# A change to a kernel

A Trainium2 kernel in raw Bass. Each change is traced through the code before it is run; then its result is given, and at the end why.

## The inputs

From the reference program:

~~~python
D_MODEL = 1024
BATCH = 1
SEQ = 256
DEPTH = 1
N_META = 16
NORM_EPS = 1e-6
HG_HEADS = 8
HG_DK = D_MODEL // HG_HEADS
HG_DV = D_MODEL // HG_HEADS
HG_WIDTH = HG_HEADS * HG_DK
HG_CHUNK = 16
MLA_HEADS = 8
QK_NOPE = 128
QK_ROPE = 64
V_HEAD = 128
Q_LORA = 256
KV_LORA = 256
ROPE_THETA = 10000.0
ATTN_BLOCK = 128
FFN_HIDDEN = ((8 * D_MODEL + 3 * 256 - 1) // (3 * 256)) * 256
IN_SIZES = (HG_WIDTH, HG_WIDTH, HG_WIDTH, HG_WIDTH,
            Q_LORA, KV_LORA, QK_ROPE,
            D_MODEL, D_MODEL)
IN_COLS = sum(IN_SIZES)
DEPTH_2 = 2
D_MIX = D_MODEL
D_CONV = D_MIX // 2
CONV_WIDTH = 31
N_HEADS = 8
HEAD_DIM = 64
D_ATTN = N_HEADS * HEAD_DIM
N_IDX_HEADS = 8
IDX_DIM = 64
TOPK_MAX = 256
Q_BLOCK = 64
POS_BLOCK = 128
LN_EPS = 1e-5
IDX_SCALE = IDX_DIM ** -0.5
IDX_W_SCALE = N_IDX_HEADS ** -0.5
DEEPNORM_ALPHA = (2.0 * DEPTH_2) ** 0.25
DEEPNORM_BETA = (8.0 * DEPTH_2) ** -0.25
D_IN = sum(IN_SIZES_2)
_drawn_inputs = setup_inputs
def setup_inputs(seed=0):
    out = dict(first_inputs(seed))
    for name, value in second_inputs(seed + 1).items():
        if name != "x":
            out[name + "_2"] = value
    return out
def setup_inputs(seed=0):
    import zlib
    import numpy as np
    out = dict(_drawn_inputs(seed))
    spreads = {}
    factors = {'b_gate': 6.228,
     'lb_logits': 2.87,
     'q_a_norm_g': 4.014,
     'kv_a_norm_g': 3.595,
     'ffn_post_g': 2.691,
     'conv_b_2': 8.0,
     'conv_ln_g_2': 8.0,
     'conv_ln_b_2': 8.0,
     'post_ln_g_2': 3.706,
     'post_ln_b_2': 4.009}
    for name, (base, spread) in spreads.items():
        noise = np.random.default_rng([zlib.crc32(name.encode()), seed]).standard_normal(out[name].shape)
        drawn = base * np.exp(spread * noise) if base else spread * noise
        out[name] = __import__('jax').numpy.asarray(drawn.astype(out[name].dtype))
    for name, factor in factors.items():
        out[name] = (out[name] * factor).astype(out[name].dtype)
    return out
~~~

## The kernel

This version passes the check below. Parts that the changes do not touch are left out, as marked.

~~~python
from contextlib import ExitStack
import numpy as np
import concourse.bass as bass
from concourse import mybir
F32 = mybir.dt.float32
F32R = mybir.dt.float32r
U32 = mybir.dt.uint32
ALU = mybir.AluOpType
ACT = mybir.ActivationFunctionType
P = 128
META = 16
SEQ = 256
L = META + SEQ
D = 1024
DC = D // P
HEADS = 8
# ... lines 17 to 21 left out
NOPE, ROPE, VDIM = 128, 64, 128
# ... lines 23 to 32 left out
HD = 64
# ... lines 34 to 40 left out
KEY_CHUNKS = [(0, 128), (128, 128), (256, 16)]
# ... lines 42 to 51 left out
        at, n = CONST[name]
# ... lines 53 to 111 left out
MLA_N = 2 * HEADS
# ... lines 113 to 140 left out
ORDER = [("start", 0)]
# ... lines 142 to 168 left out
CHUNK = {c: i for i, c in enumerate(ORDER)}
SLOT, USE, PREV = {}, {}, {}
_uses, _last = [0] * SLOTS, [None] * SLOTS
for _i, (_it, _dmas) in enumerate(STREAM):
# ... lines 173 to 179 left out
BANK = [_g % 2 for _g in range(len(ORDER))]
for _h in range(HEADS):
    BANK[CHUNK["vT", _h]], BANK[CHUNK["kT", _h]] = 2 + _h % 4, 2 + _h % 2
    BANK[CHUNK["S", _h]], BANK[CHUNK["o", _h]] = 4 + _h % 2, 6 + _h % 2
PS_AT = [0] * len(ORDER)
FFI_BANKS = (0, 1, 3, 4, 5, 6)
for _c in range(DC):
    BANK[CHUNK[part("mix", _c)]] = 4 + _c % 4
    PS_AT[CHUNK[part("mix", _c)]] = _c // 4 * SEQ
    BANK[CHUNK["ffo", _c]] = 4 + _c % 4
    PS_AT[CHUNK["ffo", _c]] = _c // 4 * SEQ
for _l in range(DEPTH2):
    BANK[CHUNK[part(f"L{_l}a", 0)]] = 3
for _c in range(4 * FFN_ITEMS):
    BANK[CHUNK[part("ffi", _c)]] = FFI_BANKS[_c % len(FFI_BANKS)]
BEFORE = [max([_p for _p in range(_g) if BANK[_p] == BANK[_g]], default=None) for _g in range(len(ORDER))]
OUT, _outs = [], dict(chunk_out=0, gated=0, h_mid=0, h_ready=0, state=0)
# ... lines 197 to 205 left out
MLA_USED = dict(wqb0=("wqb", 9), wqb1=("wqb", 11), wkvb0=("wkvb", 12), wkvb1=("wkvb", 13))
def bass_blocks(nc, a, out):
    ctx = ExitStack()
    with ctx:
# ... lines 210 to 212 left out
        def sem(name):
            if name not in sems:
                sems[name] = ctx.enter_context(nc.semaphore(name))
            return sems[name]
        ring = sb("ring", [P, SLOTS, ITEM_N])
        w_hi, w_lo = sb("w_hi", [P, PAIRS, PIECE_N], F32R), sb("w_lo", [P, PAIRS, PIECE_N], F32R)
# ... lines 219 to 249 left out
        PS = ctx.enter_context(nc.psum_tensor("PS", [P, 8, 512], F32))
# ... lines 251 to 253 left out
        ident, rotm, cosT, sinT = cst("ident"), cst("rot"), cst("cos"), cst("sin")
# ... lines 255 to 257 left out
        lb, oml = small[:, 8:16], small[:, 16:24]
        lb_e0, lb_e1, lb_m = small[:, 24:32], small[:, 32:40], small[:, 40:48]
        z = Zone(zoneA)
        hq, hk, hf, hi = z(HEADS, L), z(HEADS, L), z(HEADS, L), z(HEADS, L)
        hg = z(HEADS, SEQ)
        scoresT = Zone(zoneA, 3 * HEADS * L)(HEADS * 2, P)
# ... lines 264 to 273 stand in the diff
        z = Zone(zoneB)
        tree = z(HEADS * L)
        v_tok, v_meta = z(2, HEADS * P), z(HEADS * P)
        S1, S2 = z(HEADS, P), z(HEADS, P)
        kT_tok, kT_meta = z(HEADS, P), z(HEADS, P)
# ... lines 279 to 302 left out
        v2 = z(3, HEADS * HD)
        szc, sza = z(CC, L), z(CC, L)
        o_tok = Zone(zoneB, z.at)(2, HEADS * HD)
# ... lines 306 to 315 left out
        z_sq = Zone(zoneB, 4 * L + 3 * HEADS * HD)(DC, L)
# ... lines 317 to 329 left out
        def piece_views(i):
            name, m = PIECES[i]
            width, row, col, rows, n = pieces(name)[m]
            src = slot(name)[:, row * width:(row + rows) * width].rearrange("p (k n) -> p k n", n=width)[:, :, col:col + n]
# ... lines 334 to 339 left out
        Q_TILES = [(META, P, META + P), (META + P, P, L)]
# ... lines 341 to 348 left out
        def _(sp):
# ... lines 350 to 353 left out
            def free(name):
                before = PREV[name]
                if before in MLA_USED:
                    sp.wait_ge(sem("chunk_done"), CHUNK[MLA_USED[before]] + 1)
                elif before is not None:
                    sp.wait_ge(sem("w_lo"), SPLIT[before, len(pieces(before)) - 1] + 1)
# ... lines 360 to 382 left out
            load_twice("kpe", w_in, ROPE, 4 * D + 512)
# ... lines 384 to 416 left out
        def _(pe):
            mm = nc.tensor.matmul
# ... lines 419 to 422 left out
            def done(ins):
                ins.then_inc(sem("chunk_done"), 1)
# ... lines 425 to 432 left out
                pe.wait_ge(sem("w_lo"), i + 1)
# ... lines 434 to 454 left out
            def chunks_together(names, x, t0, ready, tail=2):
# ... lines 456 to 458 left out
                for name, m in names:
# ... lines 460 to 463 left out
                    sides.append((PS[:, BANK[g], 0:n], hi_w, lo_w))
# ... lines 465 to 481 left out
            def norm_step(tag, c, count, bank, n, dim=D, first=0):
                pe.wait_ge(sem(f"sq_{tag}"), first + c + 1)
                mm(PS[:, bank, 0:n], mean_of(dim), sq[:, (first + c) % 2, 0:n], start=(c == 0),
# ... lines 485 to 488 left out
            def linear_norm(tag, chunks, n):
# ... lines 490 to 492 left out
                mm(PS[:, 2, 0:n], mean_of(D), nrm[:, 0, 0:n], start=True, stop=False)
                pe.wait_ge(sem(f"sq_{tag}"), DC)
                mm(PS[:, 2, 0:n], mean_of(D), sq[:, (DC - 1) % 2, 0:n], start=False, stop=True)\
# ... lines 496 to 499 left out
            done(nc.tensor.transpose(PS[:, 0, 0:N_VEC], vec_rows[0:N_VEC, 0, :], ident[0:N_VEC, 0:N_VEC]))
            pe.wait_ge(sem("x_nrm"), 3)
            for c in range(DC):
# ... lines 503 to 505 left out
                nc.tensor.transpose(b[:, 0:META], x_nrm[0:META, 2, c * P:(c + 1) * P], ident[0:META, 0:META])
                for t in range(2):
                    last = nc.tensor.transpose(b[:, META + t * P:META + (t + 1) * P],
                                               x_nrm[:, t, c * P:(c + 1) * P], ident)
# ... lines 510 to 513 left out
            chunk("kpe", 0, X)
            def turn_x(c):
                g = CHUNK["start", 1 + c]
                bank_free(g)
                b = PS[:, BANK[g], :]
                nc.tensor.transpose(b[:, 0:META], m_tok[0:META, 0, c * P:(c + 1) * P], ident[0:META, 0:META])
                for t in range(2):
                    last_ = nc.tensor.transpose(b[:, META + t * P:META + (t + 1) * P],
                                                x_tok[:, t, c * P:(c + 1) * P], ident)
# ... lines 523 to 529 left out
            for l in range(DEPTH2):
                g = CHUNK["start", DC + 1 + l]
                bank_free(g)
                done(nc.tensor.transpose(PS[:, BANK[g], 0:TAPS * CC], vec_rows[0:TAPS * CC, 1 + l, :],
                                         ident[0:TAPS * CC, 0:TAPS * CC]))
            g = CHUNK["start", DC + 3]
            bank_free(g)
            for c in range(DC):
                last = nc.tensor.transpose(PS[:, BANK[g], c * META:(c + 1) * META],
                                           m_tok[0:META, 1, c * P:(c + 1) * P], ident[0:META, 0:META])
# ... lines 540 to 546 left out
            for hp in range(HEADS // 2):
                g = CHUNK["wqb", HEADS + hp]
                bank_free(g)
                for half in range(2):
                    h = 2 * hp + half
                    for i in range(2):
                        last = mm(PS[half * 64:half * 64 + 64, BANK[g], 0:SEQ], wq[h // 4][:, i, h % 4, NOPE:NOPE + ROPE],
                                  c_nrm[:, i, META:L], start=(i == 0), stop=(i == 1))
                done(last)
            def rope(tag, i, src, bank):
                if i >= 2:
                    pe.wait_ge(sem(f"{tag}_roped"), i - 1)
                rows, n = src.shape
                mm(PS[0:rows, bank + i % 2, 0:n], rotm[0:rows, 0:rows], src, start=True, stop=True)\
                    .then_inc(sem(f"{tag}_rope"), 1)
            wkv = [slot(f"wkvb{i}").rearrange("p (k h c) -> p k h c", k=2, h=4) for i in range(2)]
            for h in range(HEADS):
# ... lines 564 to 567 left out
                if h >= 3:
                    out_of_psum(pe, "wqb", 11)
                    rope("mla", h - 3, qpe[:, h - 3, :] if h < 7 else kpe[:, :], 6)
            for x, (t0, n) in enumerate(KEY_CHUNKS):
                for half in range(2):
                    linear(CHUNK["wkvb", HEADS + 2 * x + half], lambda i: c_nrm[:, 2 + i, t0:t0 + n],
                           lambda i: wkv[half][:, i, :, NOPE:NOPE + VDIM], 4 * VDIM, k=2, rows=n)
            def attention_step(i, tag, steps, s_mm, o_mm, p_buf, pt_buf, probs, lag, o_banks):
# ... lines 576 to 578 left out
                        pe.wait_ge(sem(f"{tag}_masked"), i - 1)
                    s_mm(steps[i], PS[:, 2 + i % 2, :]).then_inc(sem(f"{tag}_scores"), 1)
                j = i - lag
                if 0 <= j < n:
                    h, q0, nq, nk = steps[j]
# ... lines 584 to 594 stand in the diff
                    h, q0, nq, nk = steps[j]
# ... lines 596 to 614 stand in the diff
                if s < MLA_N:
                    chunk(*part("hg", HEADS + s), X)
                else:
                    chunk(*part("gate", s - MLA_N), X, META)
            for h in range(HEADS):
# ... lines 620 to 623 left out
                b = PS[:, BANK[g], :]
                for t in range(2):
                    nc.tensor.transpose(b[:, t * P:(t + 1) * P], hi[:, h, META + t * P:META + (t + 1) * P], ident)
                done(nc.tensor.transpose(b[0:META, 2 * P:3 * P], hi[:, h, 0:META], ident))
            out_of_psum(pe, "vT", HEADS - 1)
            for lv in range(LEVELS + 1):
                for half in range(2):
                    pe.wait_ge(sem("level_ready"), 2 * lv + half + 1)
                    for b in range(2):
                        if lv:
                            pe.wait_ge(sem("level_masked"), 4 * (lv - 1) + 2 * half + b + 1)
                        for j in range(4):
                            h, t = divmod(8 * half + 4 * b + j, 2)
                            tok = slice(META + t * P, META + (t + 1) * P)
                            last = mm(PS[:, 2 + 2 * half + b, j * P:(j + 1) * P], hk[:, h, tok], hq[:, h, tok],
# ... lines 639 to 642 left out
            for h in range(HEADS):
                g = CHUNK["kT", h]
                bank_free(g)
                nc.tensor.transpose(PS[:, BANK[g], 0:P], hk[:, h, META:META + P], ident)
                done(nc.tensor.transpose(PS[0:META, BANK[g], P:2 * P], hk[:, h, 0:META], ident))
                if h % 2:
                    chunk(*part("hg", 28 + h // 2), X, META)
                    for i in (h - 1, h):
# ... lines 651 to 658 stand in the diff
                pe.wait_ge(sem("sq_hg"), 2 * pair + 2)
                pe.wait_ge(sem("state"), HEADS)
                mm(PS[:, 2 + pair, :], mean_of(P), o_sq[:, 2 * pair:2 * pair + 2, :].rearrange("p a b -> p (a b)"),
                   start=True, stop=True).then_inc(sem("sum_hg"), 1)
            pe.wait_ge(sem("mla_o_out"), MLA_N)
            for h in range(HEADS):
# ... lines 665 to 667 left out
                for t in range(2):
                    b = PS[:, BANK[g], t * P:(t + 1) * P]
                    mm(b, v_tok[:, t, h * P:(h + 1) * P], scoresT[:, 2 * h + t, :], start=True, stop=False)
                    last = mm(b, (S1, S2)[t][:, h, :], hq[:, h, META + t * P:META + (t + 1) * P], start=False, stop=True)
                done(last)
                if h == 3:
                    head_sums(0)
                    head_sums(1)
                    chunks_together([part("mlo", 0), part("mlo", 1)], X, META, x_ready("mla"))
# ... lines 677 to 690 left out
            mm(PS[:, 2, 0:SEQ], mean_of(D), nrm[:, 1, 0:SEQ], start=True, stop=False)
            pe.wait_ge(sem("sq_fpre"), DC)
            mm(PS[:, 2, 0:SEQ], mean_of(D), f_sq[:, DC - 1, :], start=False, stop=True).then_inc(sem("sum_fpre"), 1)
            for c in range(3, 4 * FFN_ITEMS):
                chunk(*part("ffi", c), X, META)
            def ffo_chunk(c):
# ... lines 697 to 701 left out
                for q in range(4):
# ... lines 703 to 705 left out
                    for i in range(hi_w.shape[1]):
# ... lines 707 to 709 left out
                        last = three(PS[:, BANK[g], PS_AT[g]:PS_AT[g] + SEQ], hi_w[:, i, :], lo_w[:, i, :], hid_hi[:, k, :], hid_lo[:, k, :],
# ... lines 711 to 715 left out
            for l in range(DEPTH2):
# ... lines 717 to 723 left out
                for m in range(5):
                    chunk(*part(f"{T}qi", m) if m < 4 else part(f"{T}q", 0), X, q_from)
                    out_of_psum(pe, *part(f"{T}qi", m - 1) if m else (f"{T}kw", 0))
                    rope("i", 5 * l + m, qiT[:, m - 1, q_from:L] if m else kiT[0:HD, :], 4)
                    if m == 0:
                        g = CHUNK[f"{T}kw", 1]
                        bank_free(g)
                        for t in range(2):
                            last = nc.tensor.transpose(PS[:, BANK[g], 8 * t:8 * t + 8],
                                                       kiT[HD:HD + HEADS, META + t * P:META + (t + 1) * P],
                                                       ident[HD:HD + HEADS, HD:HD + HEADS])
# ... lines 735 to 740 left out
                for s in range(16):
                    t, h = divmod(s, HEADS)
                    q0, nq, nk = Q_TILES[t]
                    if s >= 2:
                        pe.wait_ge(sem("relu"), 16 * l + s - 1)
                    mm(PS[:, 2 + s % 2, 0:nk], qir[:, h // 2, q0:q0 + nq], kir[:, h % 2, 0:nk], start=True, stop=True)\
# ... lines 747 to 750 left out
                for i, (n, m) in enumerate(ROPE_FILL):
# ... lines 752 to 755 left out
                    rope("q", 8 * l + i, q2[:, i, q_from:L] if i < 4 else k2[:, i - 4, :], 4)
                out_of_psum(pe, *part(f"{T}v", 3))
                for x, (t0, n) in enumerate(KEY_CHUNKS):
                    g = CHUNK[f"{T}vt", x]
                    bank_free(g)
                    for c in range(4):
                        last = nc.tensor.transpose(PS[0:n, BANK[g], c * P:(c + 1) * P], vT2[:, c, t0:t0 + n], ident)
                    done(last)
                def dsa_attention(i):
                    A = f"{T}att"
                    if i < DSA_N[l]:
                        t, h, _, q0, nk = dsa_step(i)
                        if i >= 2:
                            pe.wait_ge(sem(f"{A}_masked"), i - 1)
                        b = PS[:, 2 + i % 2, 0:nk]
                        if i < DSA_TILES:
                            last = mm(b, q2r[:, h // 2, q0:q0 + P], k2r[:, h, 0:nk], start=True, stop=True)
                        else:
                            pe.wait_ge(sem("meta_q"), HEADS)
                            for h in range(HEADS):
                                last = mm(b, meta_q[:, h // 2, :], k2r[:, h, 0:META], start=(h == 0), stop=(h == HEADS - 1))
                        last.then_inc(sem(f"{A}_scores"), 1)
                    j = i - DSA_LAG
                    if 0 <= j < DSA_N[l]:
                        t, h, width, _, _ = dsa_step(j)
# ... lines 781 to 784 left out
                        if j >= 2:
                            pe.wait_ge(sem(f"{A}_pt_out"), j - 1)
                        p, b = at2_p[:, j % (DSA_LAG + 1), :], PS[:, 4 + j % 2, :]
                        if j < DSA_TILES:
                            for k0 in range(0, width, P):
                                last = nc.tensor.transpose(b[:, k0:k0 + P], p[:, k0:k0 + P], ident)
                        else:
                            last = nc.tensor.transpose(b[0:META, 0:P], p[:, 0:META], ident)
                        last.then_inc(sem(f"{A}_pt"), 1)
                    j = i - DSA_LAG - 1
                    if 0 <= j < DSA_TILES:
                        t, h, width, _, _ = dsa_step(j)
                        pe.wait_ge(sem(f"{A}_pt_out"), j + 1)
                        if j == HEADS:
                            pe.wait_ge(sem("att_o_out"), 2 * l + 1)
                        for k0 in range(0, width, P):
                            last = mm(PS[:, 6, h * HD:(h + 1) * HD], at2_pt[:, j % 2, k0:k0 + P],
                                      v2[:, k0 // P, h * HD:(h + 1) * HD], start=(k0 == 0), stop=(k0 == width - P))
# ... lines 803 to 806 left out
                for s in range(DSA_N[l] + DSA_LAG + 1):
                    dsa_attention(s)
                    if s == CLN_STEP[l]:
                        pe.wait_ge(sem("acc_out"), 2 * l + 2)
                        pe.wait_ge(sem("first_taps"), CC)
                        for c in range(CC):
                            last = mm(PS[:, 7, 0:n_q], mean_of(CONV_C), acc[:, c, q_from:L], start=(c == 0),
                                      stop=(c == CC - 1))
                        last.then_inc(sem(f"{T}cln_mean"), 1)
                    if s == CLN_STEP[l] + 3:
                        for c in range(CC):
                            pe.wait_ge(sem(f"sq_{T}cln"), c + 1)
                            last = mm(PS[:, 7, 0:n_q], mean_of(CONV_C), cln_sq[:, c, 0:n_q], start=(c == 0),
# ... lines 820 to 826 left out
                for c in range(4):
                    if l == 0:
                        for h in (2 * c, 2 * c + 1):
                            r = slice(h % 2 * HD, h % 2 * HD + HD)
                            mm(PS[r, TURN_BANKS[c], 0:META], v2[0:META, 0, h * HD:(h + 1) * HD],
                               meta_pt[0:META, h * META:(h + 1) * META], start=True, stop=True)
                    for t in range(2):
                        last = nc.tensor.transpose(PS[:, TURN_BANKS[c], META + t * P:META + (t + 1) * P],
                                                   o_tok[:, t, c * P:(c + 1) * P], ident)
# ... lines 836 to 838 left out
                mm(PS[:, 2, 0:L - q_from], mean_of(P), zT[:, 0, q_from:L], start=True, stop=True).then_inc(sem("pln_sum"), 1)
# ... lines 840 to 842 left out
                for z, name, bank in ((nrm[:, 0, 0:n], "p6", 5), (nrm[:, 1, 0:n], "q6", 6)):
                    pe.wait_ge(sem("pln_z"), pln(l, name))
                    mm(PS[:, bank, 0:n], mean_of(D), z, start=True, stop=False)
                pe.wait_ge(sem("pln_z"), pln(l, "z7"))
                mm(PS[:, 5, 0:n], mean_of(D), zT[:, DC - 1, q_from:L], start=False, stop=True).then_inc(sem("pln_sum"), 1)
                pe.wait_ge(sem("pln_sq"), DC * l + DC)
                mm(PS[:, 6, 0:n], mean_of(D), z_sq[:, DC - 1, q_from:L], start=False, stop=True).then_inc(sem("pln_sum"), 1)
            for half in range(2):
                pe.wait_ge(sem("h_post"), DC * (DEPTH2 - 1) + 4 * half + 4)
                for t in range(2):
                    g = CHUNK["out", 2 * half + t]
                    bank_free(g)
                    for c in range(4):
                        last = nc.tensor.transpose(PS[:, BANK[g], c * P:(c + 1) * P],
                                                   hT[:, 4 * half + c, META + t * P:META + (t + 1) * P], ident)
                    done(last)
        @block.gpsimd
        def _(pool):
# ... lines 861 to 866 left out
                    pool.wait_ge(sem("w_hi"), i - PAIRS + 1)
                sub(lo_w, src, hi_w, ALU.subtract).then_inc(sem("w_lo"), 1)
            def lo_items(first, last):
                for i in range(SPLIT[first, 0], SPLIT[last, len(pieces(last)) - 1] + 1):
                    lo_piece(i)
# ... lines 872 to 874 left out
            def first_taps(l, c):
# ... lines 876 to 884 left out
                for i, half in enumerate(FIRST_TREE):
                    pool.wait_ge(sem("first_tap"), (len(FIRST_TREE) + 1) * c + i + 1)
                    sub(taps[:, :, 0:half], taps[:, :, 0:half], taps[:, :, n - half:n], ALU.add)\
                        .then_inc(sem("first_tap"), 1)
                    n -= half
                pool.wait_ge(sem("first_tap"), (len(FIRST_TREE) + 1) * (c + 1))
# ... lines 891 to 898 stand in the diff
            for h in range(HEADS):
                if h < 6 and h % 2 == 0:
                    lo_piece(SPLIT["hgo0", 0] + h // 2)
                lo_x("hg", h, y_lo[:, h, :], y_hg[:, h, :], y_hi[:, h, :])
            lo_piece(SPLIT["hgo1", 1])
            lo_items("hgo2", "hgo3")
# ... lines 905 to 908 left out
            lo_items("mix1", "ffi1")
# ... lines 910 to 917 left out
            for j in range(0, FC, 2):
                if j + 3 < FC:
                    lo_items(f"ffi{j + 2}", f"ffi{j + 3}")
                else:
                    lo_items("ffo0", "ffo1")
                for i in (j, j + 1):
                    lo_x("hid", i, hid_lo[:, i, :], hid[:, i % 4, :], hid_hi[:, i, :])
            lo_items("ffo2", "L0a0")
            for l in range(DEPTH2):
# ... lines 927 to 934 left out
                if l == 0:
                    lo_items(f"{T}g1", f"{T}za0")
                    for c in range(CC):
                        first_taps(l, c)
                    lo_items(f"{T}za1", f"{T}wo0")
                else:
                    lo_items(f"{T}g1", f"{T}wo0")
# ... lines 942 to 945 left out
                lo_items(f"{T}wo2", f"L{l + 1}a0" if l + 1 < DEPTH2 else f"{T}wo3")
        @block.scalar
        def _(act):
            af = nc.scalar.activation
            def take(name, m, dst, f=ACT.Copy, rows=P, c0=0, n=L, view=None, count=True, ahead=True, **kw):
                g = CHUNK[name, m]
                act.wait_ge(sem("chunk_done"), g + 1)
                src = PS[0:rows, BANK[g], PS_AT[g] + c0:PS_AT[g] + c0 + n]
# ... lines 954 to 958 left out
            def round_after(name, m):
                g = CHUNK[name, m]
                act.wait_ge(sem("chunk_done"), g + 1)
                round_piece(ENDS[g] + PAIRS)
            def round_piece(i):
                if i < len(PIECES):
                    src, hi_w, _ = piece_views(i)
                    w_ready(act, PIECES[i][0])
                    af(hi_w, src, ACT.Copy).then_inc(sem("w_hi"), 1)
# ... lines 968 to 970 left out
            def split(tag, c, dst, src, ready):
                act.wait_ge(*ready)
                af(dst, src, ACT.Copy).then_inc(sem(f"hi_{tag}"), 1)
# ... lines 974 to 999 left out
            af(x_nrm[:, 0, :], x_tok[:, 0, :], ACT.Copy, scale=x_rs[:, 0:1]).then_inc(sem("x_nrm"), 1)
            take("start", 0, cols[:, 0:N_VEC], n=N_VEC)
            out_of_psum(act, "start", 0)
            for c in range(DC):
                act.wait_ge(sem("x_turned"), c + 1)
                af(x_hi[:, c, :], PS[:, 4 + c % 4, 0:L], ACT.Copy, scale=vec("mix_pre_g", c)).then_inc(sem("hi_pre"), 1)
# ... lines 1006 to 1011 left out
            take("kpe", 0, kpe)
# ... lines 1013 to 1030 left out
            for h in range(HEADS):
                take("wqb", h, qn[:, h, :], n=SEQ)
            for i in range(4):
                take("wqb", HEADS + i, qpe[:, i, :], n=SEQ)
            for h in range(HEADS):
                take("wkvb", h, kn[:, h, :])
                if h == 0:
                    out_of_psum(act, *part("hg", HEADS - 1))
                af(hq[:, h, :], hq[:, h, :], ACT.Silu).then_inc(sem("q_silu"), 1)
# ... lines 1040 to 1045 stand in the diff
                round_piece(SPLIT[part("hg", c)])
            def attention_step(i, tag, steps, s_buf, p_buf, pt_buf, r_buf, o_of, lag, late):
                n = len(steps)
                def exp():
                    h, q0, nq, nk = steps[i]
                    act.wait_ge(sem(f"{tag}_masked"), i + 1)
                    if i > lag:
                        act.wait_ge(sem(f"{tag}_pt"), i - lag)
                    af(p_buf[0:nq, i % (lag + 1), 0:nk], s_buf[0:nq, i % 2, 0:nk], ACT.Exp, scale=-1.0,
                       bias=r_buf[0:nq, i % 8, 0:1], accum_out=r_buf[0:nq, i % 8, 1:2])\
                        .then_inc(sem(f"{tag}_exp"), 1)
                if i < n and not late:
                    exp()
                j = i - lag
                if 0 <= j < n:
                    h, q0, nq, nk = steps[j]
# ... lines 1062 to 1074 stand in the diff
                    act.wait_ge(sem(f"{tag}_o"), j + 1)
                    dst = o_of(h, q0, nq)
                    if late:
                        act.wait_ge(sem(f"{tag}_inv"), j + 1)
                        af(dst, PS[0:nq, 6, 0:HD], ACT.Copy, scale=r_buf[0:nq, j % 8, 1:2])\
                            .then_inc(sem(f"{tag}_o_out"), 1)
                    else:
                        af(dst, PS[:, 6 + j % 2, 0:nq], ACT.Copy).then_inc(sem(f"{tag}_o_out"), 1)
                if i < n and late:
                    exp()
                if i < n and not late:
                    h, q0, nq, nk = steps[i]
                    act.wait_ge(sem(f"{tag}_inv"), i + 1)
                    af(p_buf[0:nq, i % (lag + 1), 0:nk], p_buf[0:nq, i % (lag + 1), 0:nk], ACT.Copy,
                       scale=r_buf[0:nq, i % 8, 1:2]).then_inc(sem(f"{tag}_probs"), 1)
            def take_gate(c):
                take(*part("gate", c), gates[:, c, :], ACT.Sigmoid, n=SEQ, bias=vec("b_gate", c))
            for s in range(MLA_N + 2):
                attention_step(s, "mla", MLA_STEPS, att_s, att_p, att_pt, att_r,
                               lambda h, q0, nq: o_mla[:, h, q0 - META:q0 - META + nq], lag=1, late=False)
                if s < MLA_N:
                    take(*part("hg", HEADS + s), (hf if s < HEADS else hi)[:, s % HEADS, :])
                else:
                    take_gate(s - MLA_N)
            out_of_psum(act, *part("hg", 2 * HEADS - 1))
            for half in range(2):
                af(flat["f"][:, 1088 * half:1088 * half + 1088], flat["f"][:, 1088 * half:1088 * half + 1088],
# ... lines 1102 to 1107 stand in the diff
                take("vT", h, v_tok[:, :, h * P:(h + 1) * P], n=2 * P,
                     view=lambda s: s.rearrange("p (t n) -> p t n", t=2), count=False)
                take("vT", h, v_meta[0:META, h * P:(h + 1) * P], rows=META, c0=2 * P, n=P)
            def take_hg(c):
                take(*part("hg", 24 + c), hg[:, c, :], ACT.Silu, n=SEQ)
# ... lines 1113 to 1116 left out
            for h in range(HEADS):
                take("kT", h, kT_tok[:, h, :], n=P, count=False)
                take("kT", h, kT_meta[0:META, h, :], rows=META, c0=P, n=P)
                if h % 2:
                    take_hg(4 + h // 2)
            for h in range(HEADS):
                act.wait_ge(sem("mla_o_out"), 2 * h + 2)
                af(x_hi[:, h, META:L], o_mla[:, h, :], ACT.Copy).then_inc(sem("hi_mla"), 1)
            warm(ACT.Sqrt)
            for h in range(HEADS):
                g = CHUNK["o", h]
                act.wait_ge(sem("chunk_done"), g + 1)
                af(o_sq[:, h, :], PS[:, BANK[g], 0:SEQ], ACT.Square).then_inc(sem("sq_hg"), 1)
# ... lines 1130 to 1144 left out
            for c in range(DC):
                g = CHUNK[part("mix", c)]
                squares("post", c, PS[:, BANK[g], PS_AT[g]:PS_AT[g] + SEQ],
                        lambda: act.wait_ge(sem("chunk_done"), g + 1), SEQ, added=True)
                round_piece(ENDS[g] + PAIRS)
            std("post", DC - 1, 2, eps_rms, nrm[:, 0, 0:SEQ])
            for c in range(DC):
                act.wait_ge(sem("h_mid"), c + 1)
                if c % 2:
                    af(u_t[:, c // 2, 0:SEQ], hT[:, c, META:L], ACT.Copy, scale=vec("ffn_pre_g", c))
                af(x_hi[:, c, META:L], hT[:, c, META:L], ACT.Copy, scale=vec("ffn_pre_g", c)).then_inc(sem("hi_fpre"), 1)
# ... lines 1156 to 1170 left out
            for c in range(DC):
# ... lines 1172 to 1175 left out
                squares("fpost", c, PS[:, BANK[g], PS_AT[g]:PS_AT[g] + SEQ],
                        lambda: act.wait_ge(sem("chunk_done"), g + 1), SEQ, added=True)
# ... lines 1178 to 1181 left out
            for l in range(DEPTH2):
# ... lines 1183 to 1185 left out
                def take_acc(pair):
                    act.wait_ge(sem(f"{T}tap"), 2 * TAPS * (pair + 1))
                    af(acc[:, 2 * pair:2 * pair + 2, META:L], PS[:, 6 + pair, :].rearrange("p (c t) -> p c t", c=2),
                       ACT.Copy).then_inc(sem("acc_out"), 1)
# ... lines 1190 to 1194 left out
                take(f"{T}kw", 0, kiT[0:HD + HEADS, :], rows=HD + HEADS)
                take(*part(f"{T}qi", 0), qiT[:, 0, q_from:L], n=n_q)
                take(f"{T}kw", 1, idx_w, n=16, view=lambda s: s.rearrange("p (t n) -> p t n", t=2), scale=IDX_W_SCALE)
                for i in range(1, 4):
                    take(*part(f"{T}qi", i), qiT[:, i, q_from:L], n=n_q)
                    if i == 1:
                        act.wait_ge(sem("i_roped"), 5 * l + 1)
                        act.wait_ge(sem("pads"), l + 1)
                        act.dma_start(kir[HD:P, 1, :], kir[0:HD, 0, :]).then_inc(sem("ki_twin"), 16)
                def take_proj(n, m):
                    dst = dict(q=q2[:, m, q_from:L], k=k2[:, m, :], v=vT2[:, m, :], zc=szc[:, m, q_from:L],
# ... lines 1206 to 1209 left out
                for s in range(16):
                    t, h = divmod(s, HEADS)
                    nk = Q_TILES[t][2]
# ... lines 1213 to 1215 left out
                    af(relu[:, s % 2, 0:nk], PS[:, 2 + s % 2, 0:nk], ACT.Relu, scale=IDX_SCALE)\
# ... lines 1217 to 1221 left out
                for i, (n, m) in enumerate(ROPE_FILL):
# ... lines 1223 to 1231 left out
                def dsa_attention(i):
                    A = f"{T}att"
                    j = i - DSA_LAG
                    if 0 <= j < DSA_N[l]:
                        width = dsa_step(j)[2]
                        act.wait_ge(sem(f"{A}_pt"), j + 1)
                        if j >= DSA_TILES:
                            af(meta_pt[0:META, :], PS[0:META, 4 + j % 2, 0:P], ACT.Copy).then_inc(sem(f"{A}_pt_out"), 1)
                        else:
                            if j >= 2:
                                act.wait_ge(sem(f"{A}_o"), j - 1)
                            af(at2_pt[:, j % 2, 0:width], PS[:, 4 + j % 2, 0:width], ACT.Copy).then_inc(sem(f"{A}_pt_out"), 1)
                    if i < DSA_N[l]:
                        nk = dsa_step(i)[4]
# ... lines 1246 to 1250 left out
                for s in range(DSA_N[l] + DSA_LAG + 1):
# ... lines 1252 to 1260 left out
                    for n, m in z_chunks(l, s):
                        last = (n, m) == ("za", 3)
                        take(*part(f"{T}{n}", m), (szc if n == "zc" else sza)[:, m, q_from:L],
                             ACT.Silu if last else ACT.Copy, n=n_q, ahead=not last)
# ... lines 1265 to 1272 left out
                act.wait_ge(sem("chunk_done"), CHUNK[f"{T}za1", 1] + 1)
# ... lines 1274 to 1287 left out
                for c in range(DC):
                    act.wait_ge(sem("pln_z"), pln(l, f"b{c}"))
                    affine = dict(scale=1.0, bias=vec("post_ln_b_2", 8 * l + c))
# ... lines 1291 to 1297 left out
        def _(dve):
# ... lines 1299 to 1304 left out
            for i, dim in enumerate(MEANS):
# ... lines 1306 to 1357 left out
            def rope(tag, i, src, dsts, t0, n, ta, bank):
                rows = src.shape[0]
                rot_, cos_ = PS[0:rows, bank + i % 2, 0:n], ta[0:rows, i % 2, 0:n]
                v.tensor_tensor(cos_, src, cosT[0:rows, t0:t0 + n], ALU.mult)
                dve.wait_ge(sem(f"{tag}_rope"), i + 1)
                v.tensor_tensor(rot_, rot_, sinT[0:rows, t0:t0 + n], ALU.mult).then_inc(sem(f"{tag}_rope_out"), 1)
                dve.wait_ge(sem(f"{tag}_rope_out"), i + 1)
                at = 0
                for dst in dsts:
                    r = slice(at, at + dst.shape[0])
                    ins = v.tensor_tensor(dst, ta[r, i % 2, 0:n], PS[r, bank + i % 2, 0:n], ALU.add)
                    at += dst.shape[0]
                ins.then_inc(sem(f"{tag}_roped"), 1)
# ... lines 1371 to 1378 stand in the diff
                    dve.wait_ge(sem(f"{tag}_scores"), i + 1)
                    if i >= 2:
                        dve.wait_ge(sem(f"{tag}_exp"), i - 1)
                    v.tensor_tensor_reduce(out=s_buf[0:nq, i % 2, 0:nk], in0=PS[0:nq, 2 + i % 2, 0:nk],
                                           in1=mask_of(q0, nq, nk), scale=-scale, scalar=BIG,
                                           op0=ALU.add, op1=ALU.min,
                                           accum_out=r_buf[0:nq, i % 8, 0:1]).then_inc(sem(f"{tag}_masked"), 1)
                j = i - lag
                if 0 <= j < len(steps):
                    nq = steps[j][2]
                    dve.wait_ge(sem(f"{tag}_exp"), j + 1)
                    v.reciprocal(r_buf[0:nq, j % 8, 1:2], r_buf[0:nq, j % 8, 1:2]).then_inc(sem(f"{tag}_inv"), 1)
            def forget(h):
                v.tensor_scalar(hf[:, h, :], hf[:, h, :], oml[:, h:h + 1], lb[:, h:h + 1], ALU.mult, ALU.add)\
# ... lines 1393 to 1398 stand in the diff
                for h in range(4 * half, 4 * half + 4):
                    forget(h)
                dve.wait_ge(sem("f_ready"), 4 * half + 4)
                s = slice(1088 * half, 1088 * half + 1088)
                v.tensor_scalar(flat["k"][:, s], flat["f"][:, s], -1.0, 1.0, ALU.mult, ALU.add)\
                    .then_inc(sem("level_ready"), 1)
            dve.wait_ge(sem("mla_o"), MLA_N)
# ... lines 1406 to 1416 left out
            for lv in range(LEVELS + 1):
                for half in range(2):
# ... lines 1419 to 1428 left out
                    hs = slice(4 * half, 4 * half + 4)
# ... lines 1430 to 1460 left out
            for h in range(HEADS):
                g = CHUNK["S", h]
                dve.wait_ge(sem("chunk_done"), g + 1)
                link(v.tensor_copy(S1[:, h, :], PS[:, BANK[g], 0:P]))
                v.scalar_tensor_tensor(out=S2[:, h, :], in0=S1[:, h, :], scalar=t128[:, h, 0:1],
                                       in1=PS[:, BANK[g], P:2 * P], op0=ALU.mult, op1=ALU.add).then_inc(sem("state"), 1)
# ... lines 1467 to 1484 left out
            dve.wait_ge(sem("chunk_done"), CHUNK["mlo3", 1] + 1)
            for c in range(DC):
                g = CHUNK[part("hgo", c)]
                dve.wait_ge(sem("chunk_done"), g + 1)
                y = PS[:, BANK[g], 0:SEQ]
# ... lines 1490 to 1493 left out
            def add_normed(name, gain, by, then=None):
                for c in range(DC + 1):
                    if c < DC:
                        g = CHUNK[name(c)]
                        y = PS[:, BANK[g], PS_AT[g]:PS_AT[g] + SEQ]
# ... lines 1499 to 1501 left out
                    if c:
                        g = CHUNK[name(c - 1)]
                        y = PS[:, BANK[g], PS_AT[g]:PS_AT[g] + SEQ]
# ... lines 1505 to 1519 left out
            def scaled(j, up_):
                g = CHUNK[ffi_chunk(j, up_)]
                y = PS[:, BANK[g], 0:SEQ]
                dve.wait_ge(sem("chunk_done"), g + 1)
# ... lines 1524 to 1540 left out
            for l in range(DEPTH2):
# ... lines 1542 to 1555 left out
                def gate_u(c):
                    out_of_psum(dve, *part(f"{T}g", c))
                    g = CHUNK[part(f"{T}a", c)]
                    dve.wait_ge(sem("chunk_done"), g + 1)
# ... lines 1560 to 1578 left out
                for s in range(16):
                    t, h = divmod(s, HEADS)
                    q0, nq, nk = Q_TILES[t]
# ... lines 1582 to 1592 left out
                for r in range(ROUNDS):
                    for t in range(2):
                        nk = Q_TILES[t][2]
                        v.max(top8[:, t, :], score[:, t, 0:nk]).then_inc(sem("top"), 1)
                    for t in range(2):
                        nk = Q_TILES[t][2]
# ... lines 1599 to 1612 left out
                for t in range(2):
                    q0, nq, nk = Q_TILES[t]
# ... lines 1615 to 1625 left out
                def normed(t):
# ... lines 1627 to 1629 left out
                    v.tensor_tensor(o_tok[:, t, :].rearrange("p (h d) -> p h d", h=HEADS),
                                    PS[:, 6, :].rearrange("p (h d) -> p h d", h=HEADS),
                                    inv.to_broadcast([P, HEADS, HD]), ALU.mult).then_inc(sem("att_o_out"), 1)
                for s in range(DSA_N[l] + DSA_LAG + 1):
                    A = f"{T}att"
                    if s < DSA_N[l]:
                        t, h, _, _, nk = dsa_step(s)
# ... lines 1637 to 1685 left out
                def shifted(c):
                    dve.wait_ge(sem("chunk_done"), CHUNK[part(f"{T}wo", c)] + 1)
# ... lines 1688 to 1690 left out
                dve.wait_ge(sem("chunk_done"), CHUNK[part(f"{T}wo", 0)] + 1)
# ... lines 1692 to 1751 left out
~~~

## The check

Each version is built for the chip and then run in the instruction-level simulator with its race detector on. The run must end, and the outputs must be finite and agree with the reference within bounds. A version can fail by a data race, a semaphore race, a deadlock, NaN or inf, wrong values, a read of memory that it has not written, or a refusal by the build. The simulator fills memory that was never written with NaN and refuses most reads of bytes that still belong to an earlier tile. The race detector takes semaphore waits and drains, with what follows from them, as order. Queue order serves between TensorE's matmuls and transposes, except in the row-tile case below; on another engine it does not order a compute instruction's write after an earlier compute instruction's read, whatever the distance. It also counts as data races, when nothing orders them, two engines on one PSUM bank and 32-partition quadrant, reads included; two matmuls from different row tiles of one tiling mode into one bank and quadrant; and two Pool instructions in which different Q7 cores both read or both write the same 16 partitions, the cores being counted from each operand's start partition. A wait on an engine's compute instruction covers its earlier compute instructions. Most reads of SBUF or PSUM bytes last written under another tensor's name are refused, padding included.

## Change 1, to the kernel above

~~~diff
--- before.py
+++ after.py
@@ -264,10 +264,10 @@
         flat = {n: v.rearrange("p h t -> p (h t)") for n, v in (("q", hq), ("k", hk), ("f", hf))}
         z = Zone(zoneB)
         c_raw, c_nrm = z(4, L), z(4, L)
-        qn, qpe, qpr = z(HEADS, SEQ), z(4, SEQ), z(4, SEQ)
-        kn, kpe, kpr = z(HEADS, L), z(L), z(L)
+        qn, qpe = z(HEADS, SEQ), z(4, SEQ)
+        kn, kpe, kpr = z(HEADS, L), z(L), z(2, L)
         vM = z(3, HEADS * VDIM)
-        att_s, att_p, att_r = z(2, L), z(2, L), z(8, 2)
+        att_s, att_p, att_r = z(2, L), z(2, 3 * P), z(8, 2)
         rope_a = att_s
         att_pt = Zone(zoneB)(2, 3 * P)
         assert z.at <= 13440
@@ -584,11 +584,9 @@
                     pe.wait_ge(sem(f"{tag}_{probs}"), j + 1)
                     if j >= 2:
                         pe.wait_ge(sem(f"{tag}_pt_out"), j - 1)
-                    for x, (k0, kn_) in enumerate(KEY_CHUNKS):
-                        m = min(kn_, nk - k0)
-                        if m > 0:
-                            last = nc.tensor.transpose(PS[0:m, 4 + j % 2, x * P:x * P + nq],
-                                                       p_buf[0:nq, j % (lag + 1), k0:k0 + m], ident[0:nq, 0:nq])
+                    for k0 in range(0, nk, P):
+                        last = nc.tensor.transpose(PS[:, 4 + j % 2, k0:k0 + nq],
+                                                   p_buf[0:nq, j % (lag + 1), k0:k0 + P], ident[0:nq, 0:nq])
                     last.then_inc(sem(f"{tag}_pt"), 1)
                 j = i - lag - 1
                 if 0 <= j < n:
@@ -596,19 +594,19 @@
                     pe.wait_ge(sem(f"{tag}_pt_out"), j + 1)
                     if j >= len(o_banks):
                         pe.wait_ge(sem(f"{tag}_o_out"), j + 1 - len(o_banks))
-                    used = [(x, min(kn_, nk - k0)) for x, (k0, kn_) in enumerate(KEY_CHUNKS) if nk > k0]
-                    for x, m in used:
-                        last = o_mm(h, x, m, nq, PS[:, o_banks[j % len(o_banks)], :], pt_buf[0:m, j % 2, x * P:x * P + nq],
-                                    dict(start=(x == 0), stop=(x == used[-1][0])))
+                    used = -(-nk // P)
+                    for x in range(used):
+                        last = o_mm(h, x, nq, PS[:, o_banks[j % len(o_banks)], :], pt_buf[:, j % 2, x * P:x * P + nq],
+                                    dict(start=(x == 0), stop=(x == used - 1)))
                     last.then_inc(sem(f"{tag}_o"), 1)
             def mla_scores(step, b):
                 h, q0, nq, nk = step
-                r = slice(64 * (h % 2), 64 * (h % 2) + 64)
                 mm(b[:, 0:nk], qn[:, h, q0 - META:q0 - META + nq], kn[:, h, 0:nk], start=True, stop=False)
-                return mm(b[:, 0:nk], qpr[r, h // 2, q0 - META:q0 - META + nq], kpr[r, 0:nk], start=False, stop=True)
-            def mla_out(h, x, m, nq, b, p_t, ends):
-                return mm(b[:, 0:nq], vM[0:m, x, h * VDIM:(h + 1) * VDIM], p_t, **ends)
+                return mm(b[:, 0:nk], qpe[:, h // 2, q0 - META:q0 - META + nq], kpr[:, h % 2, 0:nk], start=False, stop=True)
+            def mla_out(h, x, nq, b, p_t, ends):
+                return mm(b[:, 0:nq], vM[:, x, h * VDIM:(h + 1) * VDIM], p_t, **ends)
             pe.wait_ge(sem("mla_roped"), 5)
+            pe.wait_ge(sem("mla_pads"), 2)
             out_of_psum(pe, "wkvb", 13)
             for s in range(MLA_N + 2):
                 attention_step(s, "mla", MLA_STEPS, mla_scores, mla_out, att_p, att_pt, "probs", 1, (6, 7))
@@ -651,8 +649,7 @@
                         g = CHUNK["S", i]
                         bank_free(g)
                         out_of_psum(pe, "kT", i)
-                        mm(PS[:, BANK[g], 0:P], kT_meta[0:META, i, :], v_meta[0:META, i * P:(i + 1) * P],
-                           start=True, stop=True)
+                        mm(PS[:, BANK[g], 0:P], kT_meta[:, i, :], v_meta[:, i * P:(i + 1) * P], start=True, stop=True)
                         done(mm(PS[:, BANK[g], P:2 * P], kT_tok[:, i, :], v_tok[:, 0, i * P:(i + 1) * P],
                                 start=True, stop=True))
             def head_sums(pair):
@@ -891,8 +888,14 @@
                 bias = vec("conv_b_2", 4 * l + c).rearrange("p (t o) -> p t o", o=1).to_broadcast([P, META, 1])
                 sub(acc[:, c, 0:META].rearrange("p (t o) -> p t o", o=1), taps[:, :, 0:1], bias, ALU.add)\
                     .then_inc(sem("first_taps"), 1)
+            nc.gpsimd.memset(kpr[:, :, :], 0.0).then_inc(sem("mla_pads"), 1)
             lo_items("c0", "c1")
-            lo_items("kpe", "mlo1")
+            lo_items("kpe", "hg4")
+            pool.wait_ge(sem("chunk_done"), CHUNK["start", DC + 3] + 1)
+            nc.gpsimd.memset(att_p[:, 0, META + P:2 * P], 0.0)
+            nc.gpsimd.memset(att_p[:, 1, L:3 * P], 0.0)
+            nc.gpsimd.memset(vM[:, 2, :], 0.0).then_inc(sem("mla_pads"), 1)
+            lo_items("hg5", "mlo1")
             for h in range(HEADS):
                 lo_x("mla", h, x_lo[:, h, META:L], o_mla[:, h, :], x_hi[:, h, META:L])
             lo_items("mlo2", "mlo3")
@@ -1040,6 +1043,8 @@
                 if h == 3 or h == 5:
                     round_piece(SPLIT[part("hg", HEADS + h // 5)])
             for x, (t0, n) in enumerate(KEY_CHUNKS):
+                if n < P:
+                    act.wait_ge(sem("mla_pads"), 2)
                 for half in range(2):
                     take("wkvb", HEADS + 2 * x + half, vM[0:n, x, half * 512:half * 512 + 512], rows=n, n=512)
             for c in range(HEADS + 2, HEADS + 4):
@@ -1062,13 +1067,8 @@
                     act.wait_ge(sem(f"{tag}_pt"), j + 1)
                     if j >= 2:
                         act.wait_ge(sem(f"{tag}_o"), j - 1)
-                    whole, rest = nk // P, nk % P
-                    if whole:
-                        v = pt_buf[:, j % 2, 0:whole * P].rearrange("p (x q) -> p x q", q=P)[:, :, 0:nq]
-                        s = PS[:, 4 + j % 2, 0:whole * P].rearrange("p (x q) -> p x q", q=P)[:, :, 0:nq]
-                        af(v, s, ACT.Copy)
-                    af(pt_buf[0:rest, j % 2, whole * P:whole * P + nq],
-                       PS[0:rest, 4 + j % 2, whole * P:whole * P + nq], ACT.Copy).then_inc(sem(f"{tag}_pt_out"), 1)
+                    width = -(-nk // P) * P
+                    af(pt_buf[:, j % 2, 0:width], PS[:, 4 + j % 2, 0:width], ACT.Copy).then_inc(sem(f"{tag}_pt_out"), 1)
                 j = i - lag - 1
                 if 0 <= j < n:
                     h, q0, nq, nk = steps[j]
@@ -1102,6 +1102,7 @@
                    ACT.Sigmoid).then_inc(sem("f_sigmoid"), 1)
             act.wait_ge(sem("mla_probs"), MLA_N)
             act.wait_ge(sem("mla_o"), MLA_N)
+            act.wait_ge(sem("state_pads"), 1)
             for h in range(HEADS):
                 for c in TURN_FILL.get(h, ()):
                     take_gate(c)
@@ -1371,8 +1372,9 @@
             dve.wait_ge(sem("late_in"), 64)
             out_of_psum(dve, "wqb", 11)
             for i in range(4):
-                rope("mla", i, qpe[:, i, :], [qpr[:, i, :]], META, SEQ, rope_a, 6)
-            rope("mla", 4, kpe, [kpr], 0, L, rope_a, 6)
+                rope("mla", i, qpe[:, i, :], [qpe[:, i, :]], META, SEQ, rope_a, 6)
+            dve.wait_ge(sem("mla_pads"), 1)
+            rope("mla", 4, kpe, [kpr[0:HD, 0, :], kpr[HD:P, 1, :]], 0, L, rope_a, 6)
             def attention_step(i, tag, steps, scale, mask_of, s_buf, r_buf, lag):
                 if i < len(steps):
                     h, q0, nq, nk = steps[i]
@@ -1393,6 +1395,9 @@
                     .then_inc(sem("f_ready"), 1)
             for s in range(MLA_N):
                 attention_step(s, "mla", MLA_STEPS, MLA_SCALE, lambda q0, nq, nk: cst(CAUSAL[q0])[0:nq, :], att_s, att_r, 0)
+            dve.wait_ge(sem("mla_o"), MLA_N)
+            v.memset(v_meta, 0.0)
+            v.memset(kT_meta[:, :, :], 0.0).then_inc(sem("state_pads"), 1)
             dve.wait_ge(sem("q_silu"), HEADS)
             for half in range(2):
                 dve.wait_ge(sem("f_sigmoid"), half + 1)
~~~

### Trace

**1. The hunks.**
- a. zoneB: `qpr` is removed, `kpr` becomes `z(2, L)`, `att_p` becomes `z(2, 3 * P)`.
- b. PE transposes full 128-column blocks of `att_p` into PSUM banks 4/5, all 128 partitions.
- c. Output matmuls use all 128 rows of `att_pt` and `vM`; the rope matmul uses all 128 rows of `qpe` and `kpr[:, h % 2]`; PE waits `mla_pads` 2.
- d. The state matmul uses all 128 rows of `kT_meta` and `v_meta`.
- e. Pool memsets `kpr` (`mla_pads` 1), then two ranges of `att_p` and `vM[:, 2, :]` (`mla_pads` 2) behind a `chunk_done` wait.
- f. ACT waits `mla_pads` 2 before taking the 16-row key chunk.
- g. ACT copies one whole width from banks 4/5 into `att_pt`.
- h. ACT waits `state_pads` 1 before the `vT` takes.
- i. DVE ropes `qpe` in place and splits the roped key over `kpr[0:HD, 0]` and `kpr[HD:P, 1]`, behind `mla_pads` 1.
- j. DVE memsets `v_meta` and `kT_meta` after `mla_o` 16 and raises `state_pads`.

**2. Layout in zoneB, in elements.** Old: `c_raw` 0–1088, `c_nrm` –2176, `qn` –4224, `qpe` –5248, `qpr` –6272, `kn` –8448, `kpe` –8720, `kpr` –8992, `vM` –12064, `att_s` –12608, `att_p` –13152, `att_r` –13168. New: `qpe` –5248, `kn` –7424, `kpe` –7696, `kpr` 7696–8240, `vM` 8240–11312 (`vM[:, 2]` is 10288–11312), `att_s` –11856, `att_p` 11856–12624, `att_r` –12640. The total 12640 satisfies `z.at <= 13440`.

**3. Does the first memset of `kpr` hit live bytes?** It is Pool's instruction before `lo_items("c0", "c1")`, with no wait, on 7696–8240. `kpe` ends at 7696 and `vM` starts at 8240, so no printed neighbour overlaps. Where the start-phase buffers `x_tok`, `x_nrm`, `m_tok` and `vec_rows` sit is left out. The later memsets wait for `CHUNK["start", DC + 3] + 1`, the last start chunk, whose transposes read `m_tok`; the `kpr` memset has no such wait. The printed lines show no collision, and the question stays open on unprinted lines.

**4. Are the pad columns of `att_p` written before PE reads them?** `MLA_STEPS` is not printed; `MLA_N = 2 * HEADS` and `mla_o_out` at `2 * h + 2` per head indicate two query tiles per head, so step parity equals tile. With `Q_TILES`, slot 0 has nk = 144 and slot 1 has nk = 272.
- j = 0: k0 = 0, 128; columns 0:256 of slot 0 are read. Exp writes 0:144, the memset `META + P:2 * P` writes 144:256.
- j = 1: k0 = 0, 128, 256; columns 0:384 of slot 1. Exp writes 0:272, the memset `L:3 * P` writes 272:384.
- j = 14 and j = 15 repeat these slots; no step writes the pads.
PE's `wait_ge(sem("mla_pads"), 2)` names the `vM` memset, and a wait on an engine's compute instruction covers its earlier compute instructions, so both `att_p` memsets are included. The three memsets touch disjoint bytes, start at partition 0 over 128 partitions, so each Q7 core keeps its own 16. `rope_a = att_s` ends at 11856, short of `att_p`.

**5. Banks 4/5 and `att_pt`.** The transpose output `PS[:, 4 + j % 2, k0:k0 + nq]` with nq = 128 ends at column 384 of 512; input is 128 by 128. ACT's `width` is 256 for nk = 144 and 384 for nk = 272, exactly the columns written. The `_pt`, `_pt_out` and `_o` waits are unchanged and each semaphore still rises once per step. `used` is 2 or 3, matching `width`.

**6. Values of the output matmul.** j = 0, x = 1: rows 16..127 of `att_pt` are keys 144..255 with probability 0, against finite `vM[:, 1]`. j = 1, x = 2: rows 16..127 are zero against the zeroed `vM[16:128, 2]`, so no NaN arises. ACT writes `vM[0:16, 2]` only after `mla_pads` 2, which orders it after the memset. PE reads it after `out_of_psum(pe, "wkvb", 13)`; 13 = HEADS + 2·2 + 1 is the last take.

**7. Rope in place.** In `rope`, DVE first reads `src` into `cos_`, waits `mla_rope` i + 1, multiplies `rot_` with `then_inc(rope_out)`, waits `rope_out` i + 1, then writes `dst`. That last wait is on a later DVE instruction than the read of `qpe[:, i]`, so it orders the write after DVE's own read. PE's read of `qpe[:, h - 3]` is the matmul that raises `mla_rope`, covered by the earlier wait. The scores read `qpe` after `mla_roped` 5.

**8. Split key.** For i = 4, `dsts` has two 64-row pieces: r = 0:64 into `kpr[0:64, 0]`, r = 64:128 into `kpr[64:128, 1]`. `load_twice("kpe", ...)` and the old `kpr[r, 0:nk]` show both halves hold the rope key. For h = 0, `qpe[:, 0]` rows 64:128 (head 1) meet zeros in `kpr[:, 0]`; for h = 7, rows 0:64 of `qpe[:, 3]` meet zeros in `kpr[:, 1]`. Each add has one SBUF and one PSUM input starting on the output's partition. The increment sits on the second add and covers the first. `mla_pads` 1 puts the memset before both writes.

**9. Can the new waits close a cycle?** `mla_pads` is raised only by Pool, 1 then 2. Pool blocks after `hg4` on the last start chunk. That chunk precedes `wqb` on PE, and ACT's and PE's waits for `mla_pads` 2 come after the `wkvb` work. A cycle needs PE to require the `hg5` low piece before `start, DC + 3`; lines 523–529 are left out. With `part("hg", HEADS + s)` consumed in the attention loop and items holding several chunks, `hg5` belongs to later chunks, which points away from a cycle.

**10. State pads.** Offsets: `tree` 0–2176, `v_tok` –4224, `v_meta` 4224–5248, `S1`, `S2` –7296, `kT_tok` –8320, `kT_meta` 8320–9344. `v_meta` overlays `qpe`; `kT_meta` overlays `vM[:, 0]` and the start of `vM[:, 1]`. Their last readers are PE matmuls, covered by `mla_o` 16; the DVE rope write into `qpe` precedes `mla_roped`, which PE waited on before raising `mla_o`. ACT's takes into rows 0:16 follow `state_pads` 1, and the `kT` takes come later on ACT behind the same wait. PE reads after `out_of_psum`, which follows those takes. Rows 16..127 add zero times zero.

**11. The new DVE wait on `mla_o` 16.** PE's last output step, s = 17, needs `mla_pt_out` 16 and `mla_o_out` 14 from ACT's attention loop, which needs `mla_inv` 16 from DVE's loop, already issued. `f_sigmoid` is raised before ACT waits `state_pads`. Nothing on this path needs the later DVE code.

**12. Weighing.** Every padded read has a printed writer and a printed wait, the zero rows leave the sums unchanged, and no printed cycle forms. The unguarded `kpr` memset and the parity of `MLA_STEPS` depend on unprinted lines. Among printed accesses the riskiest is the in-place write of `qpe`, closed by `dve.wait_ge(sem(f"{tag}_rope_out"), i + 1)`. The forecast is a pass, with a race on start-phase bytes as the residual risk.

Verdict before the run: it passes the check (chance of passing: 72 in 100).

### Result

The version passed the check. It also gave the right result on a Trainium2 chip.

## Why change 1 passed

A near version failed with a data race:

~~~text
RaceCondition: Serialization hazard (Pool instruction with Q7 core 4 writing SBUF partitions 64-79 then Pool instruction with Q7 core 0 writing SBUF partitions 64-79): the earlier instruction is Pool instruction #20 and engine Pool is only synchronized with Pool instructions through #18 when the current instruction issues; two Q7 cores both reading, or both writing, the same 16 SBUF partitions at the same time can corrupt data and hang the Pool engine (seen on trn2 hardware). Make the Pool engine wait for the earlier instruction's completion before it issues the current one.
Earlier instruction:
[cut]
~~~

From that version to this one:

~~~diff
--- before.py
+++ after.py
@@ -607,5 +607,5 @@
                 return mm(b[:, 0:nq], vM[:, x, h * VDIM:(h + 1) * VDIM], p_t, **ends)
             pe.wait_ge(sem("mla_roped"), 5)
-            pe.wait_ge(sem("mla_pads"), 1)
+            pe.wait_ge(sem("mla_pads"), 2)
             out_of_psum(pe, "wkvb", 13)
             for s in range(MLA_N + 2):
@@ -889,9 +889,8 @@
                 sub(acc[:, c, 0:META].rearrange("p (t o) -> p t o", o=1), taps[:, :, 0:1], bias, ALU.add)\
                     .then_inc(sem("first_taps"), 1)
+            nc.gpsimd.memset(kpr[:, :, :], 0.0).then_inc(sem("mla_pads"), 1)
             lo_items("c0", "c1")
             lo_items("kpe", "hg4")
             pool.wait_ge(sem("chunk_done"), CHUNK["start", DC + 3] + 1)
-            nc.gpsimd.memset(kpr[HD:P, 0, :], 0.0)
-            nc.gpsimd.memset(kpr[0:HD, 1, :], 0.0)
             nc.gpsimd.memset(att_p[:, 0, META + P:2 * P], 0.0)
             nc.gpsimd.memset(att_p[:, 1, L:3 * P], 0.0)
@@ -1046,5 +1045,5 @@
             for x, (t0, n) in enumerate(KEY_CHUNKS):
                 if n < P:
-                    act.wait_ge(sem("mla_pads"), 1)
+                    act.wait_ge(sem("mla_pads"), 2)
                 for half in range(2):
                     take("wkvb", HEADS + 2 * x + half, vM[0:n, x, half * 512:half * 512 + 512], rows=n, n=512)
@@ -1375,4 +1374,5 @@
             for i in range(4):
                 rope("mla", i, qpe[:, i, :], [qpe[:, i, :]], META, SEQ, rope_a, 6)
+            dve.wait_ge(sem("mla_pads"), 1)
             rope("mla", 4, kpe, [kpr[0:HD, 0, :], kpr[HD:P, 1, :]], 0, L, rope_a, 6)
             def attention_step(i, tag, steps, scale, mask_of, s_buf, r_buf, lag):
~~~

The weak place was zeroing the halves of `kpr` that the rope does not write. The near version did it on Pool with `memset(kpr[HD:P, 0, :], 0.0)`, an operand starting at partition 64. The deciding rule comes from the check and the message: Q7 cores are counted from the operand's start partition, and two Pool instructions in which different cores write the same 16 partitions need a wait. Starting at 64, core 0 writes partitions 64-79. This is the message's current instruction: of the Pool lines that differ between the two versions, it alone starts at partition 64, and the passing version drops it. The earlier one, #20, has core 4 there, so it starts at partition 0; likely a low piece from `lo_items("kpe", "hg4")`. The `chunk_done` wait between them is on TensorE, and Pool was synchronized only through #18. The Trainium skill, "GPSIMD Engine Reference", states that consecutive Pool instructions are no barrier between cores.

The passing version uses `nc.gpsimd.memset(kpr[:, :, :], 0.0)`. It starts at partition 0 like the other three memsets, so core 4 writes 64-79 in all four. This memset also covers the bytes that DVE fills, `kpr[0:HD, 0, :]` and `kpr[HD:P, 1, :]`, so `dve.wait_ge(sem("mla_pads"), 1)` orders it before the rope. The passing version also gave the right result on the chip.

The trace in hindsight. Step 4 held the deciding rule, "each Q7 core keeps its own 16", but applied it to three memsets, not to the `kpr` memset of step 3. Step 8 closed that memset's order with `mla_pads` 1. Step 12 ranked `qpe` riskiest; the near version broke on `kpr`.

Step 9 is false for ACT: "come after the `wkvb` work". Its wait stands before the takes of `wkvb` 12 and 13.

Steps 3 ("with no wait", start-phase buffers), 4 (parity of `MLA_STEPS`) and 9 (use of `hg5`) rested on left-out lines or a guess. The pass settles them: no race reported on 7696–8240, no unwritten pad read, no cycle.

To carry over. When a change adds Pool memsets to zero padding, check each operand's start partition against the earlier Pool instructions that Pool is not yet synchronized with: where one of them starts at partition 0 and writes the same partitions, a start at 64 puts another Q7 core on those partitions and needs a wait or an explicit drain. A memset widened to the whole buffer must be ordered before every other writer whose data is to stay in those bytes.
